# A change to a kernel

A Trainium2 kernel in raw Bass. Each change is traced through the code before it is run; then its result is given, and at the end why.

## The inputs

From the reference program:

~~~python
D_MODEL = 1024
BATCH = 1
SEQ = 256
DEPTH = 1
N_MEM = 256
DA_HEADS = 4
DA_HEAD_DIM = 64
DA_V_DIM = 2 * DA_HEAD_DIM
DA_WIDTH = DA_HEADS * 2 * DA_HEAD_DIM
ROPE_THETA = 10000.0
Q_BLOCK = 128
SSM_WIDTH = 512
SSM_GROUP = 16
SSM_GROUPS = SSM_WIDTH // SSM_GROUP
SSM_STATE = 64
X_HEADS = 4
X_HEAD_DIM = D_MODEL // X_HEADS
N_EXPERTS = 32
TOP_K = 4
D_FF = D_MODEL
SWIGLU_LIMIT = 7.0
SWIGLU_ALPHA = 1.702
MOE_BLOCK = 256
EPS = 1e-6
IN_WIDTH = 3 * DA_WIDTH + SSM_WIDTH + 2 * D_MODEL
IN_SPLITS = (DA_WIDTH, 2 * DA_WIDTH, 3 * DA_WIDTH, 3 * DA_WIDTH + SSM_WIDTH, 3 * DA_WIDTH + SSM_WIDTH + D_MODEL)
kernel_name = 'hybrid_diffattn_s5_moe_encoder_layer'
~~~

The reference program's inputs, by name, type and shape:

~~~text
x: float32 [1, 256, 1024]
mem: float32 [1, 256, 1024]
norm_mix_g: float32 [1, 1024]
w_in: float32 [1, 1024, 4096]
lambda_q1: float32 [1, 64]
lambda_k1: float32 [1, 64]
lambda_q2: float32 [1, 64]
lambda_k2: float32 [1, 64]
subln_g: float32 [1, 128]
ssm_a_re: float32 [1, 2, 32, 64]
ssm_a_im: float32 [1, 2, 32, 64]
ssm_log_dt: float32 [1, 2, 32]
ssm_b_re: float32 [1, 2, 32, 64, 16]
ssm_b_im: float32 [1, 2, 32, 64, 16]
ssm_c_re: float32 [1, 2, 32, 16, 64]
ssm_c_im: float32 [1, 2, 32, 16, 64]
ssm_d: float32 [1, 512]
w_glu: float32 [1, 512, 1024]
w_branch_attn: float32 [1, 512, 1024]
w_branch_ssm: float32 [1, 512, 1024]
w_mix_out: float32 [1, 1024, 1024]
norm_cross_g: float32 [1, 1024]
norm_mem_g: float32 [1, 1024]
w_xq: float32 [1, 1024, 1024]
w_xkv: float32 [1, 1024, 2048]
w_xo: float32 [1, 1024, 1024]
norm_ffn_g: float32 [1, 1024]
w_router: float32 [1, 1024, 32]
b_router: float32 [1, 32]
w_e1: float32 [1, 32, 1024, 2048]
b_e1: float32 [1, 32, 2048]
w_e2: float32 [1, 32, 1024, 1024]
b_e2: float32 [1, 32, 1024]
norm_final_g: float32 [1024]
~~~

## The kernel

This version passes the check below. Parts that the changes do not touch are left out, as marked.

~~~python
from contextlib import ExitStack
import concourse.bass as bass
from concourse import mybir
F32 = mybir.dt.float32
I32 = mybir.dt.int32
ALU = mybir.AluOpType
ACT = mybir.ActivationFunctionType
AX = mybir.AxisListType
P = 128
D = 1024
L = 256
KD = D // P
NT = L // P
HEADS = 4
DH = 64
WA = 512
G, NS, HG = 32, 64, 16
TC = 8
NC = L // TC
NE, TOPK = 32, 4
SLOTS = 64
EXTRA = (L * TOPK - 1) // SLOTS
# ... lines 23 to 33 left out
C_ONE = C_UP + P
C_BLK = C_ONE + P
C_M16 = C_BLK + P
# ... lines 37 to 40 left out
C_END = C_TRI + NE
# ... lines 42 to 58 left out
def build(nc, T, out):
    ctx = ExitStack()
    with ctx:
        def sb(name, cols, parts=P, dt=F32):
            return ctx.enter_context(nc.sbuf_tensor(name, [parts, cols], dt))
        def sem(name):
            return ctx.enter_context(nc.semaphore(name))
        ring = sb("ring", 8 * 2048 + 8 * 1024)
# ... lines 67 to 74 left out
        bbar = ring[:, 22528:23552].rearrange("p (c g h) -> p c g h", c=2, g=G)
        tmp_v = ring[:, 23552:24064].rearrange("p (g h) -> p g h", g=G)
# ... lines 77 to 86 left out
        con = sb("con", C_END)
# ... lines 88 to 90 left out
        h3 = hres[:, :].rearrange("p (t n) -> p t n", t=NT)
        hnt = sb("hnt", KD * L)
        hnT = hnt[:, :].rearrange("p (k l) -> p k l", k=KD)
        a1 = sb("a1", 2048)
# ... lines 95 to 110 left out
        on = t1[:, 1024:2048].rearrange("p (t h e) -> p t h e", t=NT, h=HEADS)
        memT = t3[:, :].rearrange("p (k l) -> p k l", k=KD)
        mkT = t2[:, :].rearrange("p (k l) -> p k l", k=KD)
        mn = hnt[:, :].rearrange("p (t n) -> p t n", t=NT)
        mvn = t1[:, :].rearrange("p (t n) -> p t n", t=NT)
        big = sb("big", 1024 + 4 * HG)
        kT1 = big[:, 0:1024].rearrange("p (h l) -> p h l", h=HEADS)
        tap0 = big[:, 1024:].rearrange("p (j h) -> p j h", j=4)
# ... lines 119 to 122 left out
        ct = ct_[:, :].rearrange("p (c j n) -> p c j n", c=2, j=4)
# ... lines 124 to 129 left out
        graw = ring[0:4 * KD, 16384:16384 + P]
        gains = sb("gains", 4 * KD)
        st = sb("st", 64)
        lamb = sb("lamb", 4 * DH)
        lam8 = sb("lam8", 2 * 2 * 2 * G)
        sm = sb("sm", 3 * NT * 4 + 8)
        idx = sb("idx", NE + EXTRA + 2, dt=I32)
        pt = [ctx.enter_context(nc.psum_tensor(f"pt{i}", [P, 1024], F32)) for i in range(4)]
        PA, PB, PC, PD = range(4)
        taps_dram = nc.dram_tensor("taps_dram", [G, HG, 272], F32, kind="Internal").ap()
        s_con = sem("const_loaded"); s_x = sem("x_loaded"); s_gain = sem("gains_loaded"); s_small = sem("s5_small_loaded")
        s_braw = sem("b_loaded"); s_craw = sem("c_loaded"); s_lamb = sem("lambda_loaded"); s_mem = sem("mem_loaded")
        s_u4 = sem("u4_regrouped"); s_tapw = sem("taps_written"); s_tap0 = sem("lag0_taps_written"); s_toep = sem("toeplitz_loaded")
        s_rt = sem("router_loaded"); s_b1 = sem("expert_bias_loaded"); s_gf = sem("final_gain_loaded")
        s_out = sem("out_written"); s_dskip = sem("d_loaded")
        s_slot = [sem(f"slot{i}_loaded") for i in range(STAGE)]
        s_used = sem("slots_used")
        s_v = sem("dve_step"); s_a = sem("act_step"); s_p = sem("pool_step")
        names = """root tile0 epsv ssq u4r usb dtl mag red trig tabsrc tabp taba bspl vev utp uta ctp cta scp smx pex pwv wtp wta pvp on
            otp ota lamx laml bp s5wd kp kta k0p kse kz ltp lta ltv zp zka zkv ztp zva zvv scan enta entv mka mva
            sgm bav yp ygel ytp graw yta gls osv bsv mh xqa xsp xmx xex xpn xtp xta xop xoa xh lgp lgv lex msk
            rkp rkv gdv gdp gda cup cuv ovp ovi hn3 gfin accd rope gates qkp qka sumsq normed tokp
            tokv""".split()
        S = {n: sem(n) for n in names}
        s_w1 = [sem(f"w1_chunk{k}_loaded") for k in range(KD)]
        s_w2 = [sem(f"w2_pair{k}_loaded") for k in range(KD // 2)]
        m_sel = sem("block_selected"); m_selw = sem("block_weighted"); m_x = sem("block_gathered")
        m_xn = sem("block_tokens_copied"); m_xt = sem("block_tokens_turned"); m_xT = sem("block_tokens_ready")
        m_w1u = sem("w1_chunks_consumed"); m_w2u = sem("w2_pairs_consumed"); m_st = sem("scatter_transposed")
        m_gs = sem("scatter_ready"); m_g2 = sem("gate_clamped"); m_sig = sem("gate_sigmoid"); m_act = sem("hidden_ready")
        m_at = sem("hidden_turned"); m_hT = sem("hidden_turned_ready"); m_y = sem("y_ready"); m_v = sem("block_dve_step")
        m_sc = sem("scattered")
        cols = {"u": ("w_in", 3 * WA), "q": ("w_in", 0), "k": ("w_in", WA), "v": ("w_in", 2 * WA)}
        SLABS = [(n, *cols[n], D) for n in "uqkv"]
        for n, w, c0, rows, count in (("ga", "w_in", 4 * WA, D, 2), ("gs", "w_in", 6 * WA, D, 2), ("mk", "w_xkv", 0, D, 2),
                                      ("mv", "w_xkv", D, D, 2), ("ba", "w_branch_attn", 0, WA, 2), ("gl", "w_glu", 0, WA, 2),
                                      ("bs", "w_branch_ssm", 0, WA, 2), ("mx", "w_mix_out", 0, D, 2),
                                      ("xq", "w_xq", 0, D, 2), ("xo", "w_xo", 0, D, 2)):
# ... lines 168 to 172 left out
        def slab_done(eng, name):
            eng.wait_ge(s_used, SLAB_END[name])
        w1_dram = T["w_e1"].rearrange("a e (k p) n -> (a e) k p n", p=P)
        w2_dram = T["w_e2"].rearrange("a e (k p) n -> (a e) p k n", p=P)
# ... lines 177 to 205 left out
        offs = part(6400, NE + EXTRA + 1)
# ... lines 207 to 209 left out
        ovf = part(6552, 2 * EXTRA + 1)
# ... lines 211 to 213 left out
        blk = part(7176, 2 * EXTRA + 1)[0:NE]
        p2 = a1[:, :].rearrange("p (h t l) -> p h t l", h=HEADS, t=NT)
# ... lines 216 to 218 left out
        gfin = t1[:, 0:D]
        be1 = t3
        gffn = wi_[:, :]
        be2 = t2[:, 0:D]
# ... lines 223 to 229 stand in the diff
            for i, (slab, w, r, c) in enumerate(SLOT_USES):
                if i >= STAGE:
                    sp.wait_ge(s_used, i - STAGE + 1)
                src = T[w][0, r:r + WA, c:c + WA].rearrange("(k p) n -> p k n", p=P)
                sp.dma_start(slot[i % STAGE], src).then_inc(s_slot[i % STAGE], 16)
                if i + 1 == SLAB_END["xq1"]:
                    sp.wait_ge(S["ytp"], 1)
                    for k in range(KD):
                        load_w1(sp, None, k)
                    for k in range(KD // 2):
                        load_w2(sp, None, k)
            def refill(it, e):
                for k in range(KD):
                    sp.wait_ge(m_w1u, KD * (it - 1) + k + 1)
                    load_w1(sp, e, k)
                for kk in range(KD // 2):
                    sp.wait_ge(m_w2u, (KD // 2) * (it - 1) + kk + 1)
                    load_w2(sp, e, kk)
            with sp.Fori(1, NE) as e:
# ... lines 249 to 260 stand in the diff
            def link(ins):
                steps[0] += 1
                ins.then_inc(s_p, 1)
                pool.wait_ge(s_p, steps[0])
# ... lines 265 to 267 left out
            pool.dma_start(are, T["ssm_a_re"].rearrange("a d g p -> g (a d) p")).then_inc(s_small, 16)
            pool.dma_start(aim, T["ssm_a_im"].rearrange("a d g p -> g (a d) p")).then_inc(s_small, 16)
            pool.dma_start(ldt, T["ssm_log_dt"].rearrange("a d g -> g (a d)"),
                           allow_slow_non_contiguous=True).then_inc(s_small, 16)
            pool.wait_ge(S["graw"], 1)
            for c, n in enumerate(("ssm_c_re", "ssm_c_im")):
                for d in range(2):
                    dst = craw[:, c, :, d * NS:(d + 1) * NS]
                    src = T[n][0, d].rearrange("(j a) h p -> (a h) j p", j=4)
                    pool.dma_start(dst, src).then_inc(s_craw, 16)
            for c, n in enumerate(("ssm_b_re", "ssm_b_im")):
                for d in range(2):
                    pool.dma_start(braw[d * NS:(d + 1) * NS, c], T[n][0, d].rearrange("g p h -> p g h")).then_inc(s_braw, 16)
            for i, n in enumerate(("lambda_q1", "lambda_k1", "lambda_q2", "lambda_k2")):
                pool.dma_start(lamb[:, i * DH:(i + 1) * DH], T[n].broadcast_to([P, DH])).then_inc(s_lamb, 16)
            pool.dma_start(st[:, 32:33], T["subln_g"].rearrange("a p -> p a"), allow_slow_non_contiguous=True).then_inc(s_dskip, 16)
            pool.dma_start(st[:, 36:40], T["ssm_d"].rearrange("a (j p) -> p (a j)", p=P),
# ... lines 285 to 287 left out
            cr = ct[:, 0].rearrange("p j (a h) -> p (j a) h", h=HG)
            cn = ct[:, 1].rearrange("p j (a h) -> p (j a) h", h=HG)
            for t in range(TC):
                lr = wpow[:, 0, t, :].unsqueeze(2).to_broadcast([P, G, HG])
                li = wpow[:, 1, t, :].unsqueeze(2).to_broadcast([P, G, HG])
# ... lines 293 to 302 left out
            pool.dma_start(mn, T["mem"].rearrange("a (t p) n -> p (a t) n", p=P)).then_inc(s_mem, 16)
            pool.wait_ge(S["kse"], 1)
            pool.dma_start(taps_dram[:, :, 128:144].rearrange("(j a) h n -> (a h) j n", j=4), tap0).then_inc(s_tap0, 16)
            pool.wait_ge(s_tap0, 16)
            pool.wait_ge(s_tapw, 8 * 16)
            for t in range(TC):
                pool.dma_start(toep[HG * t:HG * (t + 1)],
                               taps_dram[:, :, HG * (TC - t):HG * (TC - t) + P].rearrange("g h n -> h g n")).then_inc(s_toep, 16)
            slab_done(pool, "bs1")
            pool.dma_start(gffn, T["norm_ffn_g"].broadcast_to([P, D])).then_inc(s_gf, 16)
            pool.dma_start(wr, T["w_router"].rearrange("a (k p) e -> p (a k) e", p=P)).then_inc(s_rt, 16)
            pool.wait_ge(S["xop"], 2)
            pool.dma_start(brt, T["b_router"].broadcast_to([P, NE])).then_inc(s_rt, 16)
            pool.memset(t2[:, 0:D], 0.0)
            link(pool.memset(t3[:, :], 0.0))
            pool.dma_start(t3[0:NE, :], T["b_e1"].rearrange("a e n -> (a e) n")).then_inc(s_b1, 16)
            pool.dma_start(t2[0:NE, 0:D], T["b_e2"].rearrange("a e n -> (a e) n")).then_inc(s_b1, 16)
            pool.dma_start(gfin, T["norm_final_g"].rearrange("(a n) -> a n", a=1).broadcast_to([P, D])).then_inc(s_gf, 16)
# ... lines 321 to 325 left out
        def _(pe):
            readers = [[], [], [], []]
            slots_used = [0]
            def take(u, *who):
                for name, n in readers[u]:
                    pe.wait_ge(S[name], n)
                readers[u] = list(who)
# ... lines 333 to 363 left out
            def turn_some(src, i, u, norm):
                pe.wait_ge(S["normed"], NT * (norm + 1))
# ... lines 366 to 371 left out
            def turn_tile(src, t, u, norm):
                pe.wait_ge(S["normed"], NT * norm + t + 1)
# ... lines 374 to 403 left out
            pe.wait_ge(s_con, 16)
            pe.wait_ge(s_gain, 64)
# ... lines 406 to 429 left out
            take(PC, ("uta", 1))
# ... lines 431 to 434 left out
            for n, src, u in ((1, qn, PD), (2, kn, PC)):
                pe.wait_ge(S["rope"], n)
                take(u, ("qka", n))
# ... lines 438 to 441 left out
            def scores(h):
                take(PD, ("smx", h + 1), ("pex", 4 * (h + 1)))
# ... lines 444 to 449 left out
            def turn_probs(h):
                pe.wait_ge(S["pwv"], h + 1)
                take(PC, ("wta", h + 1))
# ... lines 453 to 456 left out
            def values(h):
                pe.wait_ge(S["wta"], h + 1)
                if h == 0:
                    take(PA, ("on", 1))
                for t in range(NT):
                    for k in range(NT):
# ... lines 463 to 468 stand in the diff
            flipped("ga1", PB, hnT, ("gates", 2))
            turn_probs(0)
            scores(1)
# ... lines 472 to 480 left out
            pe.wait_ge(S["bspl"], 1)
            take(PB, ("kta", 1))
            for a in range(8):
                for c in range(2):
                    for j in range(4):
# ... lines 486 to 497 stand in the diff
            for r in range(8):
                u, read = ((PB, "lta"), (PD, "ltv"))[r % 2]
                take(u, (read, r // 2 + 1))
# ... lines 501 to 506 left out
            for i, (u, read) in enumerate(((PB, "zka"), (PD, "zkv"))):
                take(u, (read, 1))
# ... lines 509 to 513 left out
            turn_some(mn, 0, PC, 1)
            for i, (u, read) in enumerate(((PB, "zka"), (PD, "zkv"))):
                pe.wait_ge(S[read], 1)
                take(u, ("zva", 2 * i + 2), ("zvv", 2 * i + 2))
# ... lines 518 to 523 left out
            turn_some(mn, 1, PA, 1)
            pe.wait_ge(S["tokv"], 4)
            flipped("mk0", PC, memT, ("mka", 1))
            flipped("mk1", PD, memT, ("mka", 2))
            pe.wait_ge(S["on"], 2)
            take(PA, ("ota", 1))
            for h in range(HEADS):
# ... lines 531 to 537 stand in the diff
            pe.wait_ge(S["entv"], 1)
            take(PD, ("ygel", 1))
            for a in range(8):
                for i in range(3):
# ... lines 542 to 546 left out
            last.then_inc(S["yp"], 1)
            natural("mv1", PC, memT, ("mva", 2))
            pe.wait_ge(S["ygel"], 1)
            take(PA, ("yta", 1))
# ... lines 551 to 556 stand in the diff
            flipped("gl1", PD, yT, ("gls", 1))
            flipped("ba1", PA, oT, ("bav", 2))
            pe.wait_ge(S["osv"], 1)
            flipped("bs0", PB, osT, ("bsv", 2))
# ... lines 561 to 567 left out
            take(PC, ("xqa", 1))
            take(PD, ("xqa", 2))
# ... lines 570 to 576 left out
            for i, u in enumerate((PA, PB)):
                pe.wait_ge(S["xqa"], i + 1)
                take(u, ("xmx", i + 1), ("xex", 4 * (i + 1)))
# ... lines 580 to 586 left out
            for i, u in enumerate((PC, PD)):
                pe.wait_ge(S["xpn"], i + 1)
                take(u, ("xta", i + 1))
# ... lines 590 to 595 left out
            pe.wait_ge(S["mva"], 2)
# ... lines 597 to 611 left out
            def route(t):
                pe.wait_ge(S["tokv"], 7 + t)
                take(PB, ("lgv", t + 1))
# ... lines 615 to 623 left out
            take(PD, ("rkv", 1))
            up = con[:, C_UP:C_UP + P]
# ... lines 626 to 632 left out
            take(PA, ("gda", 1))
# ... lines 634 to 639 left out
                        last = pe.matmul(pt[PD][SLOTS * n:SLOTS * (n + 1), 0:512], sel[:, t, :],
                                         xn[:, t, 512 * n:512 * (n + 1)], start=(t == 0), stop=(t == NT - 1))
                last.then_inc(m_x, 1)
            def turn_block():
# ... lines 644 to 651 stand in the diff
            def start_output():
                take(PA)
                take(PB)
                pe.wait_ge(s_b1, 32)
                for t in range(NT):
                    for n in range(2):
                        acc = pt[(PA, PB)[t]][:, 512 * n:512 * (n + 1)]
                        pe.matmul(acc, ident, h3[:, t, 512 * n:512 * (n + 1)], start=True, stop=False)
# ... lines 660 to 665 left out
            pe.matmul(pt[PD][0:NE, 513:514], con[0:NE, C_TRI:C_TRI + NE], nbx[:, 0:1], start=True, stop=True).then_inc(S["cup"], 1)
# ... lines 667 to 669 left out
            pe.matmul(pt[PD][:, 512:512 + 2 * EXTRA + 1], ones[0:NE, :], blk[:, :], start=True, stop=True).then_inc(S["ovp"], 1)
            take(PC)
            def block_of(it, first=False):
                pe.wait_ge(m_xT, it + 1)
                for b in range(2):
                    for g in range(2):
                        pe.matmul(pt[PC][SLOTS * g:SLOTS * (g + 1), 512 * b:512 * (b + 1)], ecol,
                                  be1[:, D * b + 512 * g:D * b + 512 * (g + 1)], start=True, stop=False)
                for k in range(KD):
                    pe.wait_ge(s_w1[k], 16 * (it + 1))
                    for b in range(2):
                        for g in range(2):
                            last = pe.matmul(pt[PC][SLOTS * g:SLOTS * (g + 1), 512 * b:512 * (b + 1)], xT[:, k % 4, k // 4],
                                             w1[:, k, D * b + 512 * g:D * b + 512 * (g + 1)], start=False, stop=(k == KD - 1))
                    last.then_inc(m_w1u, 1)
                pe.wait_ge(m_sel, it + 2)
                gather()
                pe.wait_ge(m_selw, it + 1)
                if not first:
                    pe.wait_ge(m_y, it)
                for n in range(2):
                    for t in range(NT):
                        last = turn(pt[PD][:, 512 + P * (NT * n + t):512 + P * (NT * n + t + 1)],
                                    selw[:, t, SLOTS * (1 - n):SLOTS * (3 - n)])
                last.then_inc(m_st, 1)
                if first:
                    start_output().then_inc(m_sc, 1)
                else:
                    pe.wait_ge(m_gs, it)
                    scatter(False).then_inc(m_sc, 1)
                pe.wait_ge(m_act, it + 1)
                for c in range(4):
                    last = turn(pt[PC][:, P * c:P * (c + 1)], hact[:, P * c:P * (c + 1)])
                last.then_inc(m_at, 1)
                pe.wait_ge(m_xn, it + 2)
                turn_block()
                pe.wait_ge(m_hT, it + 1)
                pe.wait_ge(m_gs, it + 1)
                for k in range(KD):
                    if k % 2 == 0:
                        pe.wait_ge(s_w2[k // 2], 16 * (it + 1))
                    for n in range(2):
                        last = pe.matmul(pt[PD][SLOTS * n:SLOTS * (n + 1), 512:1024], hT[:, k % 4, k // 4],
                                         w2[:, k, 512 * n:512 * (n + 1)], start=(k == 0), stop=(k == KD - 1))
                    if k % 2:
                        last.then_inc(m_w2u, 1)
            block_of(0, first=True)
            with pe.Fori(1, NE) as e:
# ... lines 718 to 729 stand in the diff
                act.activation(scratch, src, ACT.Square, accum_out=st[:, col:col + 1]).then_inc(S["sumsq"], 1)
            def root(src, dst, n, width, count=None):
                if count is not None:
                    act.wait_ge(S["sumsq"], count)
                act.activation(st[:, dst:dst + n], st[:, src:src + n], ACT.Sqrt, scale=1.0 / width,
                               bias=st[:, 60:61]).then_inc(S["root"], 1)
            def copy(dst, src):
# ... lines 737 to 746 stand in the diff
            act.wait_ge(S["lamx"], 1)
            act.activation(st[:, 43:45], st[:, 41:43], ACT.Exp).then_inc(S["laml"], 1)
            act.wait_ge(S["mag"], 1)
# ... lines 750 to 753 left out
            slab_done(act, "u")
            copy(usb, unit(PA, "p (t n) -> p t n", t=NT)).then_inc(S["usb"], 1)
# ... lines 756 to 760 left out
            copy(wi_[:, 0:512], pt[PC][:, 0:512])
            copy(lam8[:, 0:2 * G], pt[PC][:, 512:512 + 2 * G]).then_inc(S["taba"], 1)
            act.wait_ge(S["ctp"], 1)
            copy(ct_[:, 0:512], pt[PD][:, 0:512])
            act.activation(ct_[:, 512:1024], pt[PD][:, 512:1024], ACT.Copy, scale=-1.0).then_inc(S["cta"], 1)
            act.wait_ge(s_u4, 8 * 16)
            copy(u5, u4.rearrange("p t (a h) -> p a t h", a=8)).then_inc(S["u4r"], 1)
            slab_done(act, "v")
            copy(vn, unit(PB, "p (t n) -> p t n", t=NT)).then_inc(S["vev"], 1)
            act.wait_ge(S["utp"], 1)
            copy(uT_[:, :], unit(PC)).then_inc(S["uta"], 1)
            slab_done(act, "ga0")
            act.wait_ge(S["tabp"], 1)
            copy(a1[:, 0:1024], unit(PA)).then_inc(S["gates"], 1)
            act.wait_ge(S["qkp"], 1)
            copy(t2[:, 1024:2048], unit(PD)).then_inc(S["qka"], 1)
            act.wait_ge(S["qkp"], 2)
            act.wait_ge(S["kz"], 1)
            copy(t3[0:DH, 0:1024], pt[PC][0:DH, :])
            copy(big[DH:P, 0:1024], pt[PC][DH:P, :]).then_inc(S["qka"], 1)
# ... lines 781 to 789 left out
            def copy_probs(h):
# ... lines 791 to 793 left out
                copy(wT[:, h % 2], pt[PC][:, 0:512].rearrange("p (k l) -> p k l", k=NT)).then_inc(S["wta"], 1)
            exps(0)
            slab_done(act, "ga1")
            copy(a1[:, 1024:2048], unit(PB)).then_inc(S["gates"], 1)
            copy_probs(0)
            exps(1)
            slab_done(act, "gs0")
            copy(a2[:, 0:1024], unit(PB)).then_inc(S["gates"], 1)
            copy_probs(1)
            exps(2)
            slab_done(act, "gs1")
            copy(a2[:, 1024:2048], unit(PB)).then_inc(S["gates"], 1)
# ... lines 806 to 808 left out
            copy(t1[:, 1024:2048], unit(PB)).then_inc(S["kta"], 1)
            act.wait_ge(S["kta"], 1)
            for j in range(4):
# ... lines 812 to 825 stand in the diff
            copy(ring[:, 22528:23552], unit(PB)).then_inc(S["zka"], 1)
            for i, u in enumerate((PB, PD)):
                act.wait_ge(S["ztp"], i + 1)
                for c in range(2):
                    src = pt[u][0:NS, :].rearrange("p (a c j k) -> p c k j a", a=4, c=2, j=4)[:, c]
                    dst = zst[0:NS, :, c, :].rearrange("p k (j a) -> p k j a", j=4)[:, :, :, 4 * i:4 * i + 4]
                    copy(dst, src).then_inc(S["zva"], 1)
            act.wait_ge(S["ssq"], 1)
            root(20, 46, 8, 2 * DH)
            act.activation(a1[:, :], a1[:, :], ACT.Sigmoid)
            act.activation(a2[:, :], a2[:, :], ACT.Sigmoid).then_inc(S["sgm"], 1)
            for i, u in enumerate((PC, PD)):
                slab_done(act, f"mk{i}")
# ... lines 839 to 849 stand in the diff
            copy(mvn[:, :, 512:1024], unit(PC, "p (t n) -> p t n", t=NT)).then_inc(S["mva"], 1)
            act.wait_ge(S["ytp"], 1)
            for j in range(4):
                last = copy(yT[:, j].rearrange("p (k t) -> p t k", t=TC),
                            unit(PA, "p (t j k) -> p j t k", t=TC, j=4)[:, j])
            last.then_inc(S["yta"], 1)
            slab_done(act, "gl1")
            act.activation(glu_flat, unit(PD), ACT.Sigmoid).then_inc(S["gls"], 1)
            for t in range(NT):
                act.wait_ge(S["mh"], t + 1)
                square(h3[:, t], t3[:, 0:D], 8 + t)
                root(8 + t, 10 + t, 1, D, 2 * NT + t + 1)
            for i, u in enumerate((PC, PD)):
                slab_done(act, f"xq{i}")
                copy(a2[:, 1024 * i:1024 * (i + 1)], unit(u)).then_inc(S["xqa"], 1)
            for i, u in enumerate((PA, PB)):
                act.wait_ge(S["xmx"], i + 1)
                for hh in range(2):
                    for t in range(NT):
                        n = 2 * hh + t
                        act.activation(p2[:, 2 * i + hh, t], pt[u][:, 512 * hh + L * t:512 * hh + L * (t + 1)], ACT.Exp,
                                       bias=sm[:, 4 * i + n:4 * i + n + 1], scale=(D // HEADS) ** -0.5,
                                       accum_out=sm[:, 8 + 4 * i + n:9 + 4 * i + n]).then_inc(S["xex"], 1)
            for i, u in enumerate((PC, PD)):
                act.wait_ge(S["xtp"], i + 1)
                copy(t3[:, 1024 * i:1024 * (i + 1)], unit(u)).then_inc(S["xta"], 1)
# ... lines 876 to 881 stand in the diff
                root(12 + t, 14 + t, 1, D, 3 * NT + t + 1)
            for t in range(NT):
                act.wait_ge(S["msk"], t + 1)
                act.activation(gate[:, t, :], lg[:, t, :], ACT.Exp, bias=pse[:, 0, t:t + 1]).then_inc(S["lex"], 1)
            act.wait_ge(S["gdp"], 1)
            copy(gT[0:NE], pt[PA][0:NE, 0:L]).then_inc(S["gda"], 1)
            def block_of(it):
                act.wait_ge(m_g2, it + 1)
                act.activation(hsg, hg, ACT.Sigmoid, scale=GATE_ALPHA).then_inc(m_sig, 1)
                act.wait_ge(m_st, it + 1)
                act.wait_ge(m_sc, it + 1)
                copy(part(4608, 512), pt[PD][:, 512:1024]).then_inc(m_gs, 1)
                act.wait_ge(m_at, it + 1)
                copy(part(3584, 512), pt[PC][:, 0:512]).then_inc(m_hT, 1)
                act.wait_ge(m_w2u, (KD // 2) * (it + 1))
                copy(ysb, pt[PD][:, 512:1024]).then_inc(m_y, 1)
            with act.Fori(0, NE) as e:
# ... lines 899 to 912 stand in the diff
            def link(ins):
                steps[0] += 1
                ins.then_inc(s_v, 1)
                dve.wait_ge(s_v, steps[0])
            def bc(x, shape):
                return x.to_broadcast(shape)
            def normed(norm, src, dst):
                col = 4 * norm
                dve.wait_ge(S["root"], (1, 2)[norm])
                link(dve.reciprocal(st[:, col + 2:col + 2 + NT], st[:, col + 2:col + 2 + NT]))
                for t in range(NT):
                    dve.tensor_scalar(dst[:, t], src[:, t], st[:, col + 2 + t:col + 3 + t], None, ALU.mult).then_inc(S["normed"], 1)
            def gained(norm, i, u, dst):
                dve.wait_ge(S["tokp"], 2 * norm + i + 1)
                g = gains[:, norm * KD + 4 * i:norm * KD + 4 * i + 4].unsqueeze(2).to_broadcast([P, 4, L])
                dve.tensor_tensor(dst[:, 4 * i:4 * i + 4], pt[u][:, :].rearrange("p (k l) -> p k l", k=4), g,
                                  ALU.mult).then_inc(S["tokv"], 1)
            def residual_tile(t, u, done):
                if t == 0:
                    dve.wait_ge(S["tile0"], {"mh": 1, "xh": 2}[done])
                else:
                    slab_done(dve, {"mh": "mx1", "xh": "xo1"}[done])
                dve.tensor_tensor(h3[:, t], h3[:, t], pt[u][:, :], ALU.add).then_inc(S[done], 1)
                dve.wait_ge(S[done], t + 1)
            def norm_tile(norm, t):
                col = 4 * norm + 2 + t
                dve.wait_ge(S["root"], 3 + 2 * (norm - 2) + t + 1)
                link(dve.reciprocal(st[:, col:col + 1], st[:, col:col + 1]))
                dve.tensor_scalar(xn[:, t], h3[:, t], st[:, col:col + 1], None, ALU.mult).then_inc(S["normed"], 1)
            def gained_tile(norm, t, u):
                dve.wait_ge(S["tokp"], 2 * norm + t + 1)
                g = gains[:, norm * KD:(norm + 1) * KD].unsqueeze(2).to_broadcast([P, KD, P])
                dve.tensor_tensor(hnT[:, :, P * t:P * (t + 1)], pt[u][:, :].rearrange("p (k l) -> p k l", k=KD), g,
                                  ALU.mult).then_inc(S["tokv"], 1)
            dve.memset(st[:, 60:61], EPS).then_inc(S["epsv"], 1)
# ... lines 948 to 961 left out
            dve.wait_ge(s_small, 48)
# ... lines 963 to 973 left out
            dve.tensor_scalar(ab, ab, TWO_PI / 4, None, ALU.add).then_inc(S["red"], 1)
# ... lines 975 to 1010 left out
            dve.wait_ge(s_con, 16)
# ... lines 1012 to 1048 left out
            last.then_inc(S["bspl"], 1)
# ... lines 1050 to 1057 left out
            link(dve.tensor_tensor(st[:, 45:46], st[:, 44:45], st[:, 43:44], ALU.subtract))
            link(dve.tensor_scalar(st[:, 45:46], st[:, 45:46], LAMBDA_INIT, None, ALU.subtract))
            link(dve.tensor_scalar(st[:, 33:34], st[:, 32:33], 1.0 - LAMBDA_INIT, None, ALU.mult))
            def row_max(h):
                dve.wait_ge(S["scp"], h + 1)
                link(dve.tensor_reduce(sm[:, 4:8], pt[PD][:, :].rearrange("p (i l) -> p i l", i=4), AX.X, ALU.max))
                dve.tensor_scalar(sm[:, 0:4], sm[:, 4:8], -DH ** -0.5, None, ALU.mult).then_inc(S["smx"], 1)
            def weigh(h):
                dve.wait_ge(S["pex"], 4 * (h + 1))
                link(dve.reciprocal(sm[:, 16:20], sm[:, 8:12]))
                link(dve.tensor_scalar(sm[:, 20:22], sm[:, 18:20], st[:, 45:46], None, ALU.mult))
                for t in range(NT):
                    link(dve.tensor_scalar(prob[:, 1, t], prob[:, 1, t], sm[:, 20 + t:21 + t], None, ALU.mult))
                for t in range(NT):
                    last = dve.scalar_tensor_tensor(prob[:, 0, t], prob[:, 0, t], sm[:, 16 + t:17 + t], prob[:, 1, t],
                                                    ALU.mult, ALU.add)
                last.then_inc(S["pwv"], 1)
            def way_in(times):
                for t in times:
                    ir, ii = (ipow[:, c, t, :].unsqueeze(2).to_broadcast([P, G, HG]) for c in range(2))
                    zr, zi = s5b[:, :, 0, t], s5b[:, :, 1, t]
                    link(dve.tensor_tensor(tmp_v, bbar[:, 0], ir, ALU.mult))
                    link(dve.tensor_tensor(zr, bbar[:, 1], ii, ALU.mult))
                    link(dve.tensor_tensor(zr, tmp_v, zr, ALU.subtract))
                    link(dve.tensor_tensor(tmp_v, bbar[:, 1], ir, ALU.mult))
                    link(dve.tensor_tensor(zi, bbar[:, 0], ii, ALU.mult))
                    last = dve.tensor_tensor(zi, tmp_v, zi, ALU.add)
                    if t < TC - 1:
                        link(last)
# ... lines 1087 to 1110 stand in the diff
            dve.tensor_copy(t1[:, 1024:2048], pt[PA][:, :]).then_inc(S["on"], 1)
# ... lines 1112 to 1118 stand in the diff
                dve.wait_ge(S["ztp"], i + 1)
                for c in range(2):
                    src = pt[u][NS:P, :].rearrange("p (a c j k) -> p c k j a", a=4, c=2, j=4)[:, c]
                    dst = zst[NS:P, :, c, :].rearrange("p k (j a) -> p k j a", j=4)[:, :, :, 4 * i:4 * i + 4]
# ... lines 1123 to 1125 left out
            dve.tensor_reduce(st[:, 20:28], t1[:, 0:1024].rearrange("p (i e) -> p i e", i=8), AX.X, ALU.add).then_inc(S["ssq"], 1)
            dve.wait_ge(S["root"], 3)
            link(dve.reciprocal(st[:, 46:54], st[:, 46:54]))
            dve.tensor_tensor(on, on, st[:, 46:54].rearrange("p (t h) -> p t h", t=NT).unsqueeze(3)
                              .to_broadcast([P, NT, HEADS, P]), ALU.mult).then_inc(S["on"], 1)
# ... lines 1131 to 1134 left out
            for k in range(1, NC):
                link(dve.tensor_tensor(prod, l8, xst[:, k - 1].unsqueeze(2).to_broadcast([P, 2, 2, G]), ALU.mult))
                link(dve.tensor_tensor(prod[:, 0], prod[:, 0], prod[:, 1], ALU.add))
                last = dve.tensor_tensor(xst[:, k], prod[:, 0], zst[:, k], ALU.add)
# ... lines 1139 to 1149 left out
            def gate_attention(i, u):
                slab_done(dve, f"ba{i}")
                dve.tensor_tensor(a1[:, 1024 * i:1024 * (i + 1)], a1[:, 1024 * i:1024 * (i + 1)], pt[u][:, :],
# ... lines 1153 to 1157 left out
            for i, u in enumerate((PB, PC)):
# ... lines 1159 to 1163 left out
                dve.tensor_tensor(a1[:, 1024 * i:1024 * (i + 1)], a1[:, 1024 * i:1024 * (i + 1)],
                                  a2[:, 1024 * i:1024 * (i + 1)], ALU.add).then_inc(S["bsv"], 1)
# ... lines 1166 to 1171 left out
            for i, u in enumerate((PA, PB)):
                dve.wait_ge(S["xsp"], i + 1)
                link(dve.tensor_reduce(sm[:, 24:28], pt[u][:, :].rearrange("p (i l) -> p i l", i=4), AX.X, ALU.max))
                dve.tensor_scalar(sm[:, 4 * i:4 * i + 4], sm[:, 24:28], -(D // HEADS) ** -0.5, None, ALU.mult).then_inc(S["xmx"], 1)
# ... lines 1176 to 1193 left out
            def top(t):
                dve.wait_ge(S["lgp"], t + 1)
                dve.tensor_tensor(lg[:, t], pt[PB][:, 512 * t:512 * t + NE], brt, ALU.add).then_inc(S["lgv"], 1)
# ... lines 1197 to 1217 left out
            def place(it, e, chain):
# ... lines 1219 to 1223 left out
                dve.tensor_copy(ecol, con[:, bass.ds(e, 1)].to_broadcast([P, SLOTS])).then_inc(m_sel, 1)
# ... lines 1225 to 1239 left out
            dve.tensor_copy(blk[:, 2 * EXTRA:2 * EXTRA + 1], nbx[:, 0:1]).then_inc(S["cuv"], 1)
# ... lines 1241 to 1243 left out
            tab = pt[PD][:, 512:512 + 2 * EXTRA + 1]
            link(dve.tensor_tensor(offs[:, NE:NE + EXTRA], con[:, C_IOTA:C_IOTA + EXTRA], tab[:, EXTRA:2 * EXTRA], ALU.subtract))
            link(dve.tensor_scalar(offs[:, NE:NE + EXTRA], offs[:, NE:NE + EXTRA], 1.0, float(SLOTS), ALU.add, ALU.mult))
            link(dve.tensor_scalar(ovf[:, 0:EXTRA], tab[:, 0:EXTRA], float(NE - 1), None, ALU.min))
            dve.tensor_copy(idx[:, NE:NE + EXTRA], ovf[:, 0:EXTRA])
            dve.tensor_copy(idx[:, NE + EXTRA + 1:], tab[:, 2 * EXTRA:]).then_inc(S["ovi"], 1)
            dve.wait_ge(S["ovi"], 1)
            STEPS = 3
            def block_of(it):
                n = [0]
                def chain(ins):
                    n[0] += 1
                    ins.then_inc(m_v, 1)
                    dve.wait_ge(m_v, it * STEPS + n[0])
                for t in range(NT):
                    last = dve.tensor_scalar(selw[:, t, SLOTS:2 * SLOTS], io, pse[:, 0, t:t + 1], pse[:, 1, t:t + 1],
                                             ALU.is_equal, ALU.mult)
                last.then_inc(m_selw, 1)
                dve.wait_ge(m_selw, it + 1)
                dve.wait_ge(m_w1u, KD * it + 1)
                place(it + 1, dve.value_load(idx[0:1, bass.ds(it + 1, 1)], min_val=0, max_val=NE - 1), chain)
                dve.wait_ge(m_w1u, KD * (it + 1))
                dve.tensor_scalar(hg, pt[PC][:, 0:512], GATE_MAX, None, ALU.min).then_inc(m_g2, 1)
                chain(dve.tensor_scalar(hl, pt[PC][:, 512:1024], GATE_MAX, -GATE_MAX, ALU.min, ALU.max))
                chain(dve.scalar_tensor_tensor(hgl, hl, 1.0, hg, ALU.add, ALU.mult))
                dve.wait_ge(m_sig, it + 1)
                dve.tensor_tensor(hact, hgl, hsg, ALU.mult).then_inc(m_act, 1)
                dve.wait_ge(m_x, it + 2)
                dve.tensor_copy(xgn, pt[PD][:, 0:512]).then_inc(m_xn, 1)
                dve.wait_ge(m_xt, it + 2)
                dve.tensor_copy(part(512, 512), pt[PD][:, 0:512]).then_inc(m_xT, 1)
                assert n[0] == STEPS
# ... lines 1276 to 1288 stand in the diff
        "ssm_a_re", "ssm_a_im", "ssm_log_dt", "ssm_b_re", "ssm_b_im", "ssm_c_re", "ssm_c_im", "ssm_d", "w_glu",
        "w_branch_attn", "w_branch_ssm", "w_mix_out", "norm_cross_g", "norm_mem_g", "w_xq", "w_xkv", "w_xo",
        "norm_ffn_g", "w_router", "b_router", "w_e1", "b_e1", "w_e2", "b_e2", "norm_final_g"]
def kernel(**inputs):
# ... lines 1293 to 1297 left out
    arrays, T = {}, {}
    for name in _INS:
        a = _np.ascontiguousarray(inputs[name])
        arrays[f"in_{name}"] = a
        T[name] = nc.dram_tensor(f"in_{name}", a.shape, _mybir.dt.from_np(a.dtype), kind="ExternalInput").ap()
    arrays["consts"] = constants()
    T["consts"] = nc.dram_tensor("consts", (P, C_END), F32, kind="ExternalInput").ap()
    out = nc.dram_tensor("out_dram", (1, L, D), F32, kind="ExternalOutput").ap()
    build(nc, T, out)
    r = _run(nc, [arrays], core_ids=[0])
    return r.results[0]["out_dram"]
~~~

## The check

Each version is built for the chip and then run in the instruction-level simulator with its race detector on. The run must end, and the outputs must be finite and agree with the reference within bounds. A version can fail by a data race, a semaphore race, a deadlock, NaN or inf, wrong values, a read of memory that it has not written, or a refusal by the build. The simulator fills memory that was never written with NaN and refuses most reads of bytes that still belong to an earlier tile. The race detector takes semaphore waits and drains, with what follows from them, as order. Queue order serves between TensorE's matmuls and transposes, except in the row-tile case below; on another engine it does not order a compute instruction's write after an earlier compute instruction's read, whatever the distance. It also counts as data races, when nothing orders them, two engines on one PSUM bank and 32-partition quadrant, reads included; two matmuls from different row tiles of one tiling mode into one bank and quadrant; and two Pool instructions in which different Q7 cores both read or both write the same 16 partitions, the cores being counted from each operand's start partition. A wait on an engine's compute instruction covers its earlier compute instructions. Most reads of SBUF or PSUM bytes last written under another tensor's name are refused, padding included.

## Change 1, to the kernel above

~~~diff
--- before.py
+++ after.py
@@ -223,7 +223,8 @@
         brt = t1[:, 1024:1024 + NE]
         @block.sync
         def _(sp):
-            sp.dma_start(h3, T["x"].rearrange("a (t p) n -> p (a t) n", p=P)).then_inc(s_x, 16)
+            for t in range(NT):
+                sp.dma_start(h3[:, t], T["x"][0, P * t:P * (t + 1)]).then_inc(s_x, 16)
             sp.dma_start(con[:, :], T["consts"]).then_inc(s_con, 16)
             for i, n in enumerate(("norm_mix_g", "norm_mem_g", "norm_cross_g", "norm_ffn_g")):
                 sp.dma_start(graw[i * KD:(i + 1) * KD], T[n].rearrange("a (k p) -> (a k) p", p=P)).then_inc(s_gain, 16)
@@ -249,12 +250,14 @@
                 refill(e, e)
             sp.wait_ge(S["ovi"], 1)
             n_extra = sp.value_load(idx[0:1, NE + EXTRA + 1:NE + EXTRA + 2], min_val=0, max_val=EXTRA)
-            with sp.Fori(0, EXTRA) as j:
-                with sp.If(n_extra > j):
-                    refill(NE + j, sp.value_load(idx[0:1, bass.ds(NE + j, 1)], min_val=0, max_val=NE - 1))
-            sp.wait_ge(S["gfin"], NT)
-            sp.dma_start(out.rearrange("a (t p) n -> p (a t) n", p=P), h3).then_inc(s_out, 16)
-            sp.wait_ge(s_out, 16)
+            with sp.If(n_extra > 0):
+                with sp.Fori(0, EXTRA) as j:
+                    with sp.If(n_extra > j):
+                        refill(NE + j, sp.value_load(idx[0:1, bass.ds(NE + j, 1)], min_val=0, max_val=NE - 1))
+            for t in range(NT):
+                sp.wait_ge(S["gfin"], t + 1)
+                sp.dma_start(out[0, P * t:P * (t + 1)], h3[:, t]).then_inc(s_out, 16)
+            sp.wait_ge(s_out, 16 * NT)
         @block.gpsimd
         def _(pool):
             steps = [0]
@@ -463,6 +466,13 @@
                         last = pe.matmul(pt[PA][:, 512 * t + P * h:512 * t + P * (h + 1)], wT[:, h % 2, k, P * t:P * (t + 1)],
                                          vn[:, k, P * h:P * (h + 1)], start=(k == 0), stop=(k == NT - 1))
                 last.then_inc(S["pvp"], 1)
+            pe.wait_ge(S["bspl"], 1)
+            take(PC, ("kse", 1))
+            for j in range(4):
+                for c in range(2):
+                    last = pe.matmul(pt[PC][:, P * j:P * (j + 1)], bbar[:, c, 8 * j:8 * j + 8], ct[:, c, j],
+                                     start=(c == 0), stop=(c == 1))
+            last.then_inc(S["k0p"], 1)
             pe.wait_ge(S["qka"], 2)
             pe.wait_ge(S["vev"], 1)
             scores(0)
@@ -486,12 +496,6 @@
                         last = pe.matmul(pt[PB][32 * j:32 * (j + 1), P * a:P * (a + 1)], bsplit[:, c, 8 * j + a],
                                          s5w[:, c, 8 * j + a], start=(c == 0), stop=(c == 1))
             last.then_inc(S["kp"], 1)
-            take(PC, ("kse", 1))
-            for j in range(4):
-                for c in range(2):
-                    last = pe.matmul(pt[PC][:, P * j:P * (j + 1)], bbar[:, c, 8 * j:8 * j + 8], ct[:, c, j],
-                                     start=(c == 0), stop=(c == 1))
-            last.then_inc(S["k0p"], 1)
             values(2)
             turn_probs(3)
             pe.wait_ge(S["bp"], 1)
@@ -531,7 +535,6 @@
                 for t in range(NT):
                     last = turn(pt[PA][:, L * h + P * t:L * h + P * (t + 1)], on[:, t, h])
             last.then_inc(S["otp"], 1)
-            pe.wait_ge(S["ota"], 1)
             natural("mv0", PB, memT, ("mva", 1))
             pe.wait_ge(s_toep, TC * 16)
             pe.wait_ge(S["enta"], 2)
@@ -551,6 +554,7 @@
             for t in range(TC):
                 last = turn(pt[PA][:, P * t:P * (t + 1)], y4[:, t])
             last.then_inc(S["ytp"], 1)
+            pe.wait_ge(S["ota"], 1)
             flipped("ba0", PB, oT, ("bav", 1))
             pe.wait_ge(S["yta"], 1)
             flipped("gl0", PC, yT, ("osv", 1))
@@ -644,8 +648,8 @@
                 for c in range(4):
                     last = turn(pt[PD][:, P * c:P * (c + 1)], xgn[:, P * c:P * (c + 1)])
                 last.then_inc(m_xt, 1)
-            def scatter(stop):
-                for t in range(NT):
+            def scatter(stop, tiles=range(NT)):
+                for t in tiles:
                     for n in range(2):
                         last = pe.matmul(pt[(PA, PB)[t]][:, 512 * n:512 * (n + 1)], gsc[:, n, t], ysb, start=False, stop=stop)
                 return last
@@ -718,12 +722,14 @@
                 block_of(e)
             pe.wait_ge(S["ovi"], 1)
             n_extra = pe.value_load(idx[0:1, NE + EXTRA + 1:NE + EXTRA + 2], min_val=0, max_val=EXTRA)
-            with pe.Fori(0, EXTRA) as j:
-                with pe.If(n_extra > j):
-                    block_of(NE + j)
+            with pe.If(n_extra > 0):
+                with pe.Fori(0, EXTRA) as j:
+                    with pe.If(n_extra > j):
+                        block_of(NE + j)
             pe.wait_ge(m_y, NE + n_extra)
             pe.wait_ge(m_gs, NE + n_extra)
-            scatter(True).then_inc(S["accd"], 1)
+            for t in range(NT):
+                scatter(True, (t,)).then_inc(S["accd"], 1)
         @block.scalar
         def _(act):
             def square(src, scratch, col):
@@ -737,10 +743,11 @@
                 return act.activation(dst, src, ACT.Copy)
             def unit(u, pat=None, **kw):
                 return pt[u][:, :] if pat is None else pt[u][:, :].rearrange(pat, **kw)
-            act.wait_ge(s_x, 16)
+            act.wait_ge(S["epsv"], 1)
+            act.activation(st[:, 61:62], st[:, 60:61], ACT.Sqrt)
             for t in range(NT):
+                act.wait_ge(s_x, 16 * (t + 1))
                 square(h3[:, t], hnT_flat[:, t * D:(t + 1) * D], t)
-            act.wait_ge(S["epsv"], 1)
             root(0, 2, NT, D, NT)
             act.wait_ge(s_small, 48)
             act.activation(prep[:, 258:260], prep[:, 256:258], ACT.Exp).then_inc(S["dtl"], 1)
@@ -812,14 +819,15 @@
                 for d in range(2):
                     act.dma_start(taps_dram[8 * j:8 * j + 8, :, 144 * d:144 * d + P].rearrange("a h n -> h a n"),
                                   taps[32 * j + HG * d:32 * j + HG * (d + 1)]).then_inc(s_tapw, 16)
-            act.wait_ge(s_mem, 16)
-            for t in range(NT):
-                square(mn[:, t], ring[:, 20480 + t * D:20480 + (t + 1) * D], 4 + t)
-            root(4, 6, NT, D, 2 * NT)
             copy_probs(3)
             for r in range(0, 8, 2):
                 act.wait_ge(S["ltp"], r + 1)
                 copy(ring[:, 8192 + 1024 * r:8192 + 1024 * (r + 1)], unit(PB)).then_inc(S["lta"], 1)
+                if r < 2 * NT:
+                    t = r // 2
+                    act.wait_ge(s_mem, 16)
+                    square(mn[:, t], ring[:, 20480 + t * D:20480 + (t + 1) * D], 4 + t)
+            root(4, 6, NT, D, 2 * NT)
             act.wait_ge(S["zp"], 1)
             act.wait_ge(S["k0p"], 1)
             act.wait_ge(S["kse"], 1)
@@ -839,11 +847,11 @@
                 copy(t2[:, 1024 * i:1024 * (i + 1)], unit(u)).then_inc(S["mka"], 1)
             act.wait_ge(S["otp"], 1)
             act.activation(wi_[:, :], unit(PA), ACT.Copy, scale=st[:, 33:34]).then_inc(S["ota"], 1)
-            slab_done(act, "mv0")
-            copy(mvn[:, :, 0:512], unit(PB, "p (t n) -> p t n", t=NT)).then_inc(S["mva"], 1)
             act.wait_ge(S["scan"], 1)
             for c in range(2):
                 copy(enter[0:NS, c, :, 1:NC], xst[0:NS, 0:NC - 1, c, :].rearrange("p k g -> p g k")).then_inc(S["enta"], 1)
+            slab_done(act, "mv0")
+            copy(mvn[:, :, 0:512], unit(PB, "p (t n) -> p t n", t=NT)).then_inc(S["mva"], 1)
             act.wait_ge(S["yp"], 1)
             act.activation(y4, unit(PD, "p (a t h) -> p t a h", a=8, t=TC), ACT.Gelu_apprx_tanh).then_inc(S["ygel"], 1)
             slab_done(act, "mv1")
@@ -876,6 +884,7 @@
             for i, u in enumerate((PA, PB)):
                 act.wait_ge(S["xop"], i + 1)
                 copy(hnt[:, 1024 * i:1024 * (i + 1)], unit(u)).then_inc(S["xoa"], 1)
+            act.activation(st[:, 61:62], st[:, 60:61], ACT.Sqrt)
             for t in range(NT):
                 act.wait_ge(S["xh"], t + 1)
                 square(h3[:, t], a1[:, 0:D], 12 + t)
@@ -899,14 +908,15 @@
                 block_of(e)
             act.wait_ge(S["ovi"], 1)
             n_extra = act.value_load(idx[0:1, NE + EXTRA + 1:NE + EXTRA + 2], min_val=0, max_val=EXTRA)
-            with act.Fori(0, EXTRA) as j:
-                with act.If(n_extra > j):
-                    block_of(NE + j)
-            act.wait_ge(S["accd"], 1)
+            with act.If(n_extra > 0):
+                with act.Fori(0, EXTRA) as j:
+                    with act.If(n_extra > j):
+                        block_of(NE + j)
+            act.activation(st[:, 61:62], st[:, 60:61], ACT.Sqrt)
             for t in range(NT):
-                square(pt[(PA, PB)[t]][:, :], a1[:, 0:D], 16 + t)
-                act.wait_ge(S["sumsq"], 4 * NT + t + 1)
-            root(16, 18, NT, D)
+                act.wait_ge(S["accd"], t + 1)
+                square(pt[(PA, PB)[t]][:, :], a1[:, t * D:(t + 1) * D], 16 + t)
+                root(16 + t, 18 + t, 1, D, 4 * NT + t + 1)
         @block.vector
         def _(dve):
             steps = [0]
@@ -1087,24 +1097,29 @@
                     else:
                         last.then_inc(S["bp"], 1)
                         dve.wait_ge(S["bp"], 1)
+            def lag0():
+                dve.wait_ge(S["k0p"], 1)
+                k0 = tmp_v.rearrange("p (j a) h -> p j a h", j=4)
+                bm = con[:, C_BLK:C_BLK + P].rearrange("p (a h) -> p a h", a=8).unsqueeze(1).to_broadcast([P, 4, 8, HG])
+                link(dve.tensor_tensor(k0, pt[PC][:, 0:512].rearrange("p (j a h) -> p j a h", j=4, a=8), bm, ALU.mult))
+                k0s = lamb[:, 0:64].rearrange("p (j h) -> p j h", j=4)
+                link(dve.tensor_reduce(k0s, k0.rearrange("p j a h -> p j h a"), AX.X, ALU.add))
+                for j in range(4):
+                    last = dve.scalar_tensor_tensor(tap0[:, j], con[:, C_M16:C_M16 + HG], st[:, 36 + j:37 + j],
+                                                    k0s[:, j], ALU.mult, ALU.add)
+                last.then_inc(S["kse"], 1)
+                dve.wait_ge(S["kse"], 1)
             dve.wait_ge(S["tabp"], 1)
             for h, times in enumerate((range(0, 3), range(3, 6), range(6, TC), ())):
                 row_max(h)
                 weigh(h)
+                if h == 0:
+                    lag0()
                 way_in(times)
-            dve.wait_ge(S["k0p"], 1)
-            k0 = tmp_v.rearrange("p (j a) h -> p j a h", j=4)
-            bm = con[:, C_BLK:C_BLK + P].rearrange("p (a h) -> p a h", a=8).unsqueeze(1).to_broadcast([P, 4, 8, HG])
-            link(dve.tensor_tensor(k0, pt[PC][:, 0:512].rearrange("p (j a h) -> p j a h", j=4, a=8), bm, ALU.mult))
-            k0s = lamb[:, 0:64].rearrange("p (j h) -> p j h", j=4)
-            link(dve.tensor_reduce(k0s, k0.rearrange("p j a h -> p j h a"), AX.X, ALU.add))
-            for j in range(4):
-                last = dve.scalar_tensor_tensor(tap0[:, j], con[:, C_M16:C_M16 + HG], st[:, 36 + j:37 + j],
-                                                k0s[:, j], ALU.mult, ALU.add)
-            last.then_inc(S["kse"], 1)
             for r in range(1, 8, 2):
                 dve.wait_ge(S["ltp"], r + 1)
                 dve.tensor_copy(ring[:, 8192 + 1024 * r:8192 + 1024 * (r + 1)], pt[PD][:, :]).then_inc(S["ltv"], 1)
+            normed(1, mn, mn)
             dve.wait_ge(S["pvp"], HEADS)
             dve.wait_ge(S["wtp"], HEADS)
             dve.wait_ge(s_tapw, 8 * 16)
@@ -1112,7 +1127,6 @@
             dve.wait_ge(S["on"], 1)
             dve.wait_ge(S["zp"], 2)
             dve.tensor_copy(ring[:, 23552:24576], pt[PD][:, :]).then_inc(S["zkv"], 1)
-            normed(1, mn, mn)
             dve.wait_ge(S["wta"], HEADS)
             gained(1, 0, PC, memT)
             for i, u in enumerate((PB, PD)):
@@ -1276,13 +1290,14 @@
             with dve.Fori(0, NE) as e:
                 block_of(e)
             n_extra = dve.value_load(idx[0:1, NE + EXTRA + 1:NE + EXTRA + 2], min_val=0, max_val=EXTRA)
-            with dve.Fori(0, EXTRA) as j:
-                with dve.If(n_extra > j):
-                    block_of(NE + j)
+            with dve.If(n_extra > 0):
+                with dve.Fori(0, EXTRA) as j:
+                    with dve.If(n_extra > j):
+                        block_of(NE + j)
             dve.wait_ge(s_gf, 32)
-            dve.wait_ge(S["root"], 8)
-            link(dve.reciprocal(st[:, 18:18 + NT], st[:, 18:18 + NT]))
             for t in range(NT):
+                dve.wait_ge(S["root"], 8 + t)
+                link(dve.reciprocal(st[:, 18 + t:19 + t], st[:, 18 + t:19 + t]))
                 dve.scalar_tensor_tensor(h3[:, t], pt[(PA, PB)[t]][:, :], st[:, 18 + t:19 + t], gfin, ALU.mult,
                                          ALU.mult).then_inc(S["gfin"], 1)
 _INS = ["x", "mem", "norm_mix_g", "w_in", "lambda_q1", "lambda_k1", "lambda_q2", "lambda_k2", "subln_g",
~~~

### Trace

1. Hunks in order.
- SP splits the x load into two DMAs on `s_x`. It wraps the extra loop in `If(n_extra > 0)` and splits the output store by tile.
- PE moves the lag-0 matmuls (PC, `k0p`, `kse`) ahead of `scores(0)` and drops the old copy.
- PE moves `wait_ge(S["ota"], 1)` from before `mv0` to before `ba0`.
- PE `scatter` gains `tiles`; `accd` now rises twice.
- ACT adds dummy Sqrt writes to `st[:, 61:62]`, splits the x wait, moves the mem squares between `lta` copies, puts `enta` before the `mv0` copy, and makes the final norm per tile with scratch `a1[:, t*D:(t+1)*D]`.
- DVE adds `lag0()` after `weigh(0)`, moves `normed(1, mn, mn)` up, and makes the final scaling per tile.

2. The x load. SP issues `sp.dma_start(h3[:, t], ...).then_inc(s_x, 16)` for t=0 and t=1 with no wait between. ACT runs `act.wait_ge(s_x, 16 * (t + 1))`, then `square(h3[:, t], ...)`. Shapes agree: [128, 1024] on both sides. The t=1 wait asks for 32, the total, so both have landed. The t=0 wait asks for 16 out of a possible 32. Is the 16 that of DMA 0 alone?

3. The Trainium skill's DMA page says that a DMA's 16 increments come from engines that finish independently, that completion is not FIFO per issuing engine, and that two DMAs in flight on one semaphore let a wait pass before the first has landed. Each DMA here spans 128 partitions, so k=16 for each. For example, 10 increments from DMA 0 and 6 from DMA 1 reach 16 with six engines' shares of tile 0 missing. No other wait lies between: the added `act.wait_ge(S["epsv"], 1)` follows a DVE memset, which says nothing of either DMA. Before the change one DMA stood behind the wait. The other multi-DMA counts whose waits are printed mostly ask for the full sum (`s_gain` 64, `s_small` 48, `s_b1` 32, `s_out` 16*NT), and the slots and w1 chunks have a semaphore each. The t=0 wait can therefore be met by different increments. This is a fault.

4. Dummy Sqrt. Input `st[:, 60:61]` is written by the DVE memset that increments `epsv`, and the wait stands before the first use. The output column 61 is read by no printed line. Later users of column 61 in left-out lines cannot be seen. The operands are SBUF fp32, legal for ACT.

5. Lag-0 on PE. `take(PC, ("kse", 1))` waits on PC's earlier reader `("qka", 2)`. ACT raises that after its last copy from PC, and after `cta`, so `ct` is written. `bspl` 1 comes from DVE after `bbar`. The next PC user, `turn_probs(0)`, takes PC and so waits `kse` 1. Can this cycle? DVE needs `scp` 1 for `row_max(0)`; PE issues `scores(0)` after the matmuls without needing `kse`. Then `weigh(0)` raises `pwv`, and `lag0` needs only `k0p`. No cycle.

6. `lag0` buffers. `k0` is `tmp_v`, ring 23552:24064, which `way_in(0..2)` writes next. The reduce reading it is linked, and `dve.wait_ge(S["kse"], 1)` closes the function. `bbar` is 22528:23552, disjoint. `k0s` reuses `lamb`, whose lambda use lies before `lamx` on DVE. The `s_dskip` wait covering `st[:, 36:40]` is in left-out lines, but the earlier use of `st[:, 32:33]` on DVE is still ahead of it. Pool reads `tap0` after `kse`.

7. Mem squares. r=0 handles t=0, r=2 handles t=1, and r=4 and 6 do nothing. The squares write ring 20480:22528, outside the `lta` range 8192:16384 and `bbar`. Counts: x gives `sumsq` 2, mem gives 4, and root asks for `2 * NT` = 4. Root is still its second increment. `normed(1)` waits root 2, so both squares have read `mn` before the in-place write. DVE reaches it after all `ltv` copies, so ACT's `ltp` 7 wait can be met. PE's readers of `mn` wait for `normed`.

8. `ota` move. `mv0` writes PB, not PA, and the next PA use is `take(PA, ("yta", 1))`, which waits `ota` through the readers list. `ba0`, the first reader of `oT`, still has its wait. ACT's copy over `t1` follows `slab_done(act, "mv0")`, issued on PE after the `on` turns. ACT now waits `scan` before `mva`; PE needs `enta` 2 before y and `mva` 1 only at `ba0`'s take of PB. No cycle appears.

9. Final norm. `accd` 1 frees PA while PE writes PB; ACT squares PA, DVE then scales PA after root 8, and ACT goes to PB: different banks. Root totals: 1, 2, 3, then 4–5, 6–7, so 8 and 9 are right. `sumsq` asks 9 and 10 after 8. Could the t=0 scratch, `a1[:, 0:D]`, overwrite `ysb` or `gsc` while PE runs the t=1 scatter? The definition of `part` and of `ysb` is left out, so this stays open and carries no verdict.

10. Output and loops. SP waits `gfin` t+1 for tile t, and `s_out` 32 is the full sum. `If(n_extra > 0)` skips only trips whose inner `If` would fail, on PE, ACT, DVE and SP alike. The counts `NE + n_extra` are unaffected.

11. Weighing. The PSUM moves, counts and extra-block branches close. What remains is the first wait on the split x load: `wait_ge(s_x, 16)` with two unordered DMAs on `s_x`. It is met at the very start of the kernel, and the possible `a1` overlap comes last. The forecast is a semaphore race on `s_x`; the remaining doubt is whether the detector orders increments of two DMAs on one queue.

Verdict before the run: it fails with a semaphore race (chance of passing: 30 in 100).

### Result

The version failed with a semaphore race.

~~~text
SemaphoreRace: Activation (I-2203) waits for semaphore $101 x_loaded >= 16, which can be met by SP (I-52) (incremented it to 16) and also by SP (I-53) (incremented it to 32): on hardware the wait may pass after either.
~~~

## Trying a fix

Step 3 found this fault: I-52 and I-53 are the tile loads, both raising `x_loaded`, and I-2203 is ACT's first wait for 16. One repair is to give each load its own count; a second semaphore keeps both in flight, where a wait between them on SP would serialise them.

~~~diff
--- before.py
+++ after.py
@@ -139,4 +139,5 @@
         taps_dram = nc.dram_tensor("taps_dram", [G, HG, 272], F32, kind="Internal").ap()
         s_con = sem("const_loaded"); s_x = sem("x_loaded"); s_gain = sem("gains_loaded"); s_small = sem("s5_small_loaded")
+        s_x1 = sem("x_tile1_loaded")
         s_braw = sem("b_loaded"); s_craw = sem("c_loaded"); s_lamb = sem("lambda_loaded"); s_mem = sem("mem_loaded")
         s_u4 = sem("u4_regrouped"); s_tapw = sem("taps_written"); s_tap0 = sem("lag0_taps_written"); s_toep = sem("toeplitz_loaded")
@@ -225,5 +226,5 @@
         def _(sp):
             for t in range(NT):
-                sp.dma_start(h3[:, t], T["x"][0, P * t:P * (t + 1)]).then_inc(s_x, 16)
+                sp.dma_start(h3[:, t], T["x"][0, P * t:P * (t + 1)]).then_inc((s_x, s_x1)[t], 16)
             sp.dma_start(con[:, :], T["consts"]).then_inc(s_con, 16)
             for i, n in enumerate(("norm_mix_g", "norm_mem_g", "norm_cross_g", "norm_ffn_g")):
@@ -747,5 +748,5 @@
             act.activation(st[:, 61:62], st[:, 60:61], ACT.Sqrt)
             for t in range(NT):
-                act.wait_ge(s_x, 16 * (t + 1))
+                act.wait_ge((s_x, s_x1)[t], 16)
                 square(h3[:, t], hnT_flat[:, t * D:(t + 1) * D], t)
             root(0, 2, NT, D, NT)
~~~

Each semaphore now receives one DMA's 16 increments, so each wait proves that its own tile landed. One more semaphore should fit. A left-out wait on `s_x` would now cover tile 0 only, though the printed x wait is ACT's. The larger risk is hidden by the first fault: the t=0 final square writes `a1[:, 0:D]` while PE may still read `ysb` or `gsc` for tile 1, and their place is left out. Chance of passing: 66 in 100.

The patched version passed the check.

The pass confirms that separate counts close the race, and the patched version was not run on a chip. The patch cures the fault: both loads stay in flight and the per-tile waits are kept, so nothing of the change is given up. The forecast's `a1` risk, which it said rested on left-out lines, brought no failure. The run did not test the other hunks one by one, and no other printed place needs mending.

## Why change 1 failed

The deciding rule is the one that step 3 takes from the Trainium skill's DMA page: two DMAs in flight on one semaphore can fill a wait for the first. Before the change a single DMA raised `s_x`, which protected the wait for 16. A chip could be harmed: that page reports stale partitions observed on trn2 in one test program with this pattern, and here ACT could square unloaded parts of tile 0. That damage was not run on this kernel.

The trace in hindsight. The forecast was right, by the true cause. Step 3 decided it, and its example of increments recounts correctly.

Step 7 is false in "the `lta` range 8192:16384": `lta` copies run at r = 0, 2, 4, 6, so the last ends at 15360, and 15360:16384 belongs to `ltv` at r = 7. The finding there, no overlap with 20480:22528, stands. Step 3 calls the `epsv` wait added; the diff moves it up from below the squares, and it still says nothing of either DMA.

The message settles step 11's doubt: the detector does not order the two increments. Step 9's `a1` question rested on left-out lines and was not called a fault; the patched version keeps that scratch, so the check accepts it. Step 6 left the `s_dskip` wait to unseen lines.

To carry over. When one DMA is split into several that increment the same semaphore, check every wait on it: a wait for less than the sum of all that may be in flight does not show which transfer landed, so each piece waited on separately needs its own semaphore, unless the later piece's increments are ordered after the wait for the earlier piece or after the increments which that wait counts.
